# A change to a kernel

A Trainium2 kernel in Tile. Each change is traced through the code before it is run; then its result is given, and at the end why.

## The inputs

From the reference program:

~~~python
D_MODEL = 1024
BATCH = 1
SEQ = 256
DEPTH = 2
N_HEADS = 16
HEAD_DIM = D_MODEL // N_HEADS
N_MIXERS = 2
GRID_W = 64
NA_ROWS = 8
NA_COLS = 16
DIL_GROUPS = ((128, 1), (512, 4), (2048, 16))
N_GROUPS = len(DIL_GROUPS)
BAND_BLOCK = 128
D_FF = -(-8 * D_MODEL // (3 * 256)) * 256
RMS_EPS = 1e-6
NEG_INF = -1e30
N_A_LAYERS = (DEPTH + 1) // 2
N_B_LAYERS = DEPTH // 2
MEM_LEN = 256
EPS = 1e-6
N_NORMS = 8
D_FF_2 = 2816
RW_HEADS = 8
RW_HEAD_DIM = 64
RW_WIDTH = RW_HEADS * RW_HEAD_DIM
RW_DECAY_RANK = 64
RW_AAA_RANK = 64
RW_GATE_RANK = 128
RW_LN_EPS = 64e-5
RW_SIZES = (RW_WIDTH, RW_WIDTH, RW_WIDTH, RW_DECAY_RANK, RW_AAA_RANK, RW_GATE_RANK)
RW_IN = 3 * RW_WIDTH + RW_DECAY_RANK + RW_AAA_RANK + RW_GATE_RANK
RT_HEADS = 4
RT_KEY_DIM = 128
RT_VAL_DIM = 128
RT_WIDTH = RT_HEADS * RT_VAL_DIM
RT_CHUNK = 128
RT_ROPE_BASE = 10000.0
RT_SIZES = (RT_HEADS * RT_KEY_DIM, RT_HEADS * RT_KEY_DIM, RT_WIDTH, RT_WIDTH)
RT_IN = 2 * RT_HEADS * RT_KEY_DIM + 2 * RT_WIDTH
def setup_inputs(seed=0):
    out = dict(first_inputs(seed))
    for name, value in second_inputs(seed + 1).items():
        if name != "x":
            out[name + "_2"] = value
    return out
def setup_inputs(seed=0):
    import zlib
    import numpy as np
    out = dict(_drawn_inputs(seed))
    spreads = {}
    factors = {'mem_norm_g_2': 3.376,
     'rw_w2_2': 3.726,
     'rw_a0_2': 3.626,
     'rw_k_k_2': 2.827,
     'rw_ln_g_2': 6.831,
     'rw_ln_b_2': 6.542,
     'rt_gn_g_2': 6.495,
     'rt_gn_b_2': 6.355,
     'dsa_q_norm_g_2': 6.546,
     'dsa_kv_norm_g_2': 8.0,
     'sc_conv_b_2': 55.553}
    for name, (base, spread) in spreads.items():
        noise = np.random.default_rng([zlib.crc32(name.encode()), seed]).standard_normal(out[name].shape)
        drawn = base * np.exp(spread * noise) if base else spread * noise
        out[name] = __import__('jax').numpy.asarray(drawn.astype(out[name].dtype))
    for name, factor in factors.items():
        out[name] = (out[name] * factor).astype(out[name].dtype)
    return out
~~~

## The kernel

This version passes the check below. Parts that the changes do not touch are left out, as marked.

~~~python
from contextlib import ExitStack
import numpy as np
import concourse.bass as bass
import concourse.tile as tile
from concourse import mybir
from concourse.masks import make_identity
F32 = mybir.dt.float32
F32R = mybir.dt.float32r
BF16 = mybir.dt.bfloat16
AF = mybir.ActivationFunctionType
ALU = mybir.AluOpType
AX = mybir.AxisListType
PSUM = bass.MemoryType.PSUM
P = 128
D = 1024
S = 256
NT = S // P
KT = D // P
FF = 2816
WC = 1024
# ... lines 21 to 28 stand in the diff
def first(f):
    def g(self, *a, **k):
        with self.tc.high_priority():
            return f(self, *a, **k)
# ... lines 33 to 36 left out
class Net:
    def __init__(self, ctx, tc, inputs, arrays):
# ... lines 39 to 42 left out
        self.cst = ent(tc.tile_pool(name="cst", bufs=1))
        self.xp = ent(tc.tile_pool(name="xp", bufs=1))
        self.np_ = ent(tc.tile_pool(name="np", bufs=2))
        self.ap = ent(tc.tile_pool(name="sb", bufs=2))
        self.dr = ent(tc.tile_pool(name="dr", bufs=1, space=bass.MemoryType.DRAM))
        self.ps = ent(tc.tile_pool(name="ps", bufs=2, space=PSUM))
        nc = self.nc
        self.ident = self.cst.tile([P, P], F32, name="ident")
        make_identity(nc, self.ident)
# ... lines 52 to 59 left out
    def t(self, name, *dims, dt=F32):
        n = int(np.prod(dims))
        tag, size, bufs = next(z for z in SLOTS if n <= z[1])
        v = self.ap.tile([P, size], dt, tag=tag, name=name, bufs=bufs)[:, :n]
        if len(dims) == 1:
            return v
        ax = "abcd"[:len(dims)]
        return v.rearrange(f"p ({' '.join(ax)}) -> p {' '.join(ax)}", **dict(zip(ax, dims)))
    def pt(self, tag, name, *dims):
        return self.ps.tile([P, *dims], F32, tag=tag, name=name, bufs=4 if tag == "acc" else 2)
# ... lines 70 to 76 left out
    def blocks(self, name, ws):
        ch, n = [], []
        for w in ws:
            nk = max(i for i in (1, 2, 4, 8) if i * w.shape[1] <= WC)
            ch.append([pk(w, k, nk, slice(0, w.shape[1])) for k in range(0, KT, nk)])
            n.append((w.shape[1], nk))
        it = iter(self.stream(name, sum(ch, [])))
        return [[(next(it), cols, nk) for _ in c] for c, (cols, nk) in zip(ch, n)]
    def split(self, src, cols=D, kt=1):
        nc = self.nc
        n = kt * cols
        raw, h, l = (self.ap.tile([P, WC], dt, tag=t, name=t, bufs=WBUFS[t])[:, :n] for t, dt in (("wr", F32), ("wh", F32R), ("wl", F32R)))
        nc.sync.dma_start(raw, src)
        self.split_to(h, l, raw)
        return (h.rearrange("p (k c) -> p k c", k=kt), l.rearrange("p (k c) -> p k c", k=kt))
    def split_to(self, a, b, src):
        self.nc.scalar.activation(a, src, AF.Copy)
        self.nc.vector.tensor_sub(b, src, a.bitcast(F32))
    def mm3(self, ps, xh, xl, wh, wl, start, stop):
        t = self.nc.tensor
        t.matmul(ps, xh, wh, start=start, stop=False)
        t.matmul(ps, xh, wl, start=False, stop=False)
        t.matmul(ps, xl, wh, start=False, stop=stop)
# ... lines 100 to 112 left out
    def table(self, src, name, *dims):
        t = self.t(name, *dims)
        self.nc.sync.dma_start(t, src)
        return t
    def rstd(self, ss, n, eps, scale=1.0):
# ... lines 118 to 126 left out
    def squares(self, src):
        ss = self.np_.tile([P, 2], F32, tag="ss", name="ss", bufs=6)
# ... lines 129 to 133 left out
    def post_norm(self, tt, acc, gb, scale):
        nc = self.nc
        ss = self.squares(lambda n: acc[n])
        hg = []
        for n in range(2):
            t = self.np_.tile([P, 512], F32, tag="hg", name="hg", bufs=3)
            nc.vector.tensor_mul(t, acc[n], gb[:, n * 512:(n + 1) * 512])
            hg.append(t)
        r = self.rstd(ss, D, EPS, scale)
        for n in range(2):
            xs = self.x[tt][:, n * 512:(n + 1) * 512]
            nc.vector.scalar_tensor_tensor(xs, hg[n], r, xs, op0=ALU.mult, op1=ALU.add)
    def xhalf(self, tt, x=None):
        x = (x or self.x)[tt]
        return lambda n: x[:, n * 512:(n + 1) * 512]
    @first
    def pre_norm(self, tt, gcol, x=None):
        nc = self.nc
        for n in range(2):
            tp = self.pt("tr", "tp", 4, P)
# ... lines 154 to 161 left out
    def pre_norm_full(self, tt, gcol):
        nc = self.nc
        r = self.rstd(self.squares(self.xhalf(tt)), D, EPS)
        dg = self.np_.tile([P, P], F32, tag="dg", name="dg")
        nc.vector.tensor_scalar_mul(dg, self.ident, r)
        for n in range(2):
            tp = self.pt("tr", "tp", 4, P)
            for k in range(4):
                nc.tensor.matmul(tp[:, k, :], self.x[tt][:, (4 * n + k) * P:(4 * n + k + 1) * P], dg, start=True, stop=True)
            t = self.np_.tile([P, 4, P], F32, tag="xg", name="xg")
            nc.vector.tensor_mul(t, tp, gcol[:, 4 * n:4 * n + 4].unsqueeze(2).to_broadcast([P, 4, P]))
            k, c = slice(4 * n, 4 * n + 4), slice(tt * P, tt * P + P)
            self.split_to(self.xh[:, k, c], self.xl[:, k, c], t)
# ... lines 175 to 178 left out
    def rows(self, rs):
        nc = self.nc
        ps = self.pt("tr", "rbp", S)
        for tt in range(NT):
            dg = self.np_.tile([P, P], F32, tag="dg", name="dg")
            nc.vector.tensor_scalar_mul(dg, self.ident, rs[tt])
            nc.tensor.matmul(ps[:, tt * P:(tt + 1) * P], self.ones, dg, start=True, stop=True)
        t = self.t("rb", S)
        nc.scalar.copy(t, ps)
        return t
    def proj_tok(self, w, c0, cn, x=None, skew=False):
        xh, xl = x or (self.xh, self.xl)
        ps = [self.pt("mm", "pt", 512)[:, :cn] for tt in range(NT)]
        nk = w[0][0].shape[1]
        for tt, i in [(t, i) for t in range(NT) for i in range(len(w))] if skew else [(t, i) for i in range(len(w)) for t in range(NT)]:
# ... lines 194 to 199 left out
    def proj_feat(self, w, c0, cn=P, nkt=KT, x=None):
        ps = self.pt("mm", "pf", S)[:cn, :]
        xh, xl = x or (self.xh, self.xl)
        k = 0
        for wh, wl in w:
            for j in range(wh.shape[1]):
                self.mm3(ps, wh[:, j, c0:c0 + cn], wl[:, j, c0:c0 + cn], xh[:, k, :], xl[:, k, :],
                         k == 0, k == nkt - 1)
                k += 1
        return ps
    def tail(self, part, done, early=1, beside=iter(())):
        for tt, k in [(0, 0), (0, 1)] + [(1, k) for k in range(early)] + [(0, 2), (0, 3)]:
            for n in range(2):
                part(k, tt, n)
            next(beside, None)
        done(0)
        for n in range(2):
# ... lines 217 to 223 stand in the diff
        self.out_begun = True
        ws = {}
        def part(i, tt, n):
            t, c, k = slice(tt * P, tt * P + P), slice(n * 512, n * 512 + 512), order[i]
            self.mm3(acc[tt][n], oh[k // 4][:, k % 4, t], ol[k // 4][:, k % 4, t], ws[i][0][:, 0, c], ws[i][1][:, 0, c],
                     i == 0, i == nkt - 1)
        for i in range(nkt):
            ws[i] = self.split(wo[order[i]])
            if i < nkt - 4:
                for tt in range(NT):
                    for n in range(2):
                        part(i, tt, n)
                    next(beside, None)
# ... lines 237 to 243 stand in the diff
            oh = self.ap.tile([P, KT, S], F32R, tag="UV", name="oh", bufs=1)
            r = [[oh[:, 0:4], oh[:, 4:8]]] + r
        return r
    def softmax(self, s, sums):
        nc = self.nc
        rv = self.np_.tile([P, 1], F32, tag="rv", name="rv", bufs=4)
        nc.vector.reciprocal(rv, sums)
        nc.vector.tensor_scalar_mul(s, s, rv)
    def col(self, name):
        return self.np_.tile([P, 1], F32, tag=name, name=name, bufs=6)
    def ph_na(self):
# ... lines 255 to 258 left out
        wo = self.stream("na_o", [pk(inp["na_w_o"][0], i, 1, slice(0, D)) for i in range(8)])
# ... lines 260 to 265 left out
        bias = []
        for tt in range(NT):
            q, k = slice(tt * P, tt * P + P), slice(96 * tt, 96 * tt + 160)
            bias.append(full[:, r[None, k] - r[q, None] + 7, c[q, None], c[None, k]])
        bias = self.dram("na_bias", np.stack(bias, axis=2).reshape(8, 2, P, 320).transpose(0, 2, 1, 3))
        xn = self.dram("x_na", inp["x"][0][NA_ORDER])
        xn = [self.table(xn[tt * P:tt * P + P], "mx", D) for tt in range(NT)]
# ... lines 273 to 275 left out
        oh, ol = self.heads_out(True)
        v = [self.t("v", D) for tt in range(NT)]
        for g in range(2):
            ws = [self.split(*c) for c in wv[g]]
            for tt, ps in enumerate(self.proj_tok(ws, 0, 512, skew=g == 0)):
                nc.scalar.mul(v[tt][:, 512 * g:512 * g + 512], ps, rs[tt])
        self.load_x()
        gb = self.bcast_gain(self.dram("na_gpost", inp["norm_mix_post"][0]))
# ... lines 284 to 287 left out
        work = []
        for j in range(8):
            bt = self.table(bias[j], "bt", 2, 320)
            ws = [self.split(*c) for c in wqk[j]]
            q, k = self.t("q", S), self.t("k", S)
            for t, c, f in ((q, 0, rb8), (k, P, rb)):
                nc.vector.tensor_mul(t, self.proj_feat(ws, c), f)
                for z in work:
                    next(z, None)
            work = work[-1:] + [self.na_heads(j, v, q, k, bt, oh[j // 4][:, j % 4, :], ol[j // 4][:, j % 4, :])]
        for z in work:
            next(z, None)
        self.out_proj(wo, oh, ol, gb, 1.0, beside=work[1])
    def na_heads(self, j, v, q, k, bt, oh, ol):
        nc = self.nc
        ss, pts = {}, []
        for tt in range(NT):
            w = slice(96 * tt, 96 * tt + 160)
            for hh in range(2):
                r = slice(64 * hh, 64 * hh + 64)
                sp = self.pt("acc", "sp", 160)
# ... lines 309 to 311 left out
                sums, nmx = self.col("sums"), self.col("nmx")
# ... lines 313 to 316 left out
        for hh in range(2):
# ... lines 318 to 324 left out
        ot = self.pt("acc" if j < 7 else "mm", "ot", S)
        for kk in range(2):
# ... lines 327 to 332 left out
    def ph_dil(self):
# ... lines 334 to 337 left out
        wo = self.stream("dil_o", [pk(inp["dil_w_o"][0], i, 1, slice(0, D)) for i in range(8)])
# ... lines 339 to 342 left out
        neg = np.float32(-1e30)
        half = lambda g, b: slice(256 + 64 * ((g - 1) ^ b), 320 + 64 * ((g - 1) ^ b))
        for tt in range(NT):
# ... lines 346 to 355 left out
        bias = self.dram("dil_bias", tb)
# ... lines 357 to 362 left out
        for tt in range(NT):
            nc.sync.dma_start(self.x[tt], xd[tt * P:tt * P + P])
        oh, ol = self.heads_out(True)
        work = iter(())
        for j in range(8):
            if j % 2 == 0:
                v = [self.t("v", 3, 256) for tt in range(NT)]
                for i in range(2):
                    ws = [self.split(*c) for c in wv[j + i]]
# ... lines 372 to 384 left out
            for g in range(3):
                ws = [self.split(*c) for c in wqk[3 * j + g]]
# ... lines 387 to 391 left out
            work = self.dil_heads(j, v, q, k, bt, half, oh[j // 4][:, j % 4, :], ol[j // 4][:, j % 4, :])
        next(work)
        gb = self.bcast_gain(self.dram("dil_gpost", inp["norm_mix_post"][1]))
        self.out_proj(wo, oh, ol, gb, 1.0, beside=work)
    def dil_heads(self, j, v, q, k, bt, half, oh, ol):
        nc = self.nc
        ss, pts = {}, {}
        for tt in range(NT):
            tr = slice(tt * P, tt * P + P)
            sp = [self.pt("acc", "sp", 384) for hh in range(2)]
# ... lines 402 to 410 left out
            for hh in range(2):
                s = ss[hh, tt] = self.t("s", 384)
                sums, nmx = self.col("sums"), self.col("nmx")
# ... lines 414 to 418 left out
        for tt in range(NT):
# ... lines 420 to 426 left out
        ot = self.pt("acc" if j < 7 else "mm", "ot", S)
        for tt in range(NT):
# ... lines 429 to 438 left out
    def ffn(self, name, wg, wu, wd, gpre, gpost, scale):
# ... lines 440 to 446 left out
        acc = [[self.pt("acc", "acc", 512) for n in range(2)] for tt in range(NT)]
        hT, ws = {}, {}
# ... lines 449 to 457 left out
        def turn(i, hs):
            hh, hl = hT[i] = [self.t(n, 2, S, dt=F32R) for n in ("hh", "hl")]
            for tt in range(NT):
                t = slice(tt * P, tt * P + P)
                tp = self.pt("tr", "tp", 2, P)
                for k in range(2):
                    nc.tensor.transpose(tp[:, k, :], hs[tt][:, k * P:(k + 1) * P], self.ident)
                self.split_to(hh[:, :, t], hl[:, :, t], tp)
                yield
# ... lines 467 to 481 left out
        gb = self.bcast_gain(self.dram(name + "_gpost", gpost))
# ... lines 483 to 485 left out
    def mem_norm(self):
# ... lines 487 to 490 left out
        for tt in range(NT):
            m = self.table(mem[tt * P:(tt + 1) * P, :], "mx", D)
            ss = self.squares(lambda n: m[:, 512 * n:512 * n + 512])
            nc.vector.tensor_scalar_mul(m, m, self.rstd(ss, D, EPS))
            for n in range(2):
                tp = self.pt("tr", "tp", 4, P)
# ... lines 497 to 508 left out
            kv = self.ap.tile([P, 2, D], F32, tag="UV", name="kv", bufs=1)
# ... lines 510 to 528 left out
        for _ in range(steps):
            next(self.mem[l], None)
    def xattn(self, l):
# ... lines 532 to 534 left out
        wo = self.stream(f"xo{l}", [pk(inp["xa_wo_2"][l], c, 1, slice(0, D)) for c in range(4)])
# ... lines 536 to 540 left out
        gb = self.bcast_gain(self.dram(f"x{l}_gpost", ng[5]))
        oh, ol = ([self.t(n, 4, S, dt=F32R)] for n in ("oh", "ol"))
        rb = self.rows(rs)
        nc.vector.tensor_scalar_mul(rb, rb, 128.0 ** -0.5)
        work = []
        for h in range(4):
            if h % 2 == 0:
                ws = [self.split(*c) for c in wq[h // 2]]
# ... lines 549 to 552 left out
            work = work[-2:] + [self.xa_head(h, q, k, v, oh[0], ol[0])]
        for z in work:
            next(z, None)
        last = (next(z, None) for z in (work[1], work[2], work[2]))
        self.out_proj(wo, oh, ol, gb, 1.0, beside=last, early=1)
    def xa_head(self, h, q, k, v, oh, ol):
        nc = self.nc
        ss = []
        for tt in range(NT):
            sp = self.pt("acc", "sp", S)
            nc.tensor.matmul(sp, q[:, tt * P:(tt + 1) * P], k[:, h, :], start=True, stop=True)
            sums, nmx = self.col("sums"), self.col("nmx")
# ... lines 565 to 570 left out
        pt = self.pt("tr", "ptp", 2, S)
        for tt in range(NT):
            for kk in range(2):
                nc.tensor.transpose(pt[:, kk, tt * P:(tt + 1) * P], ss[tt][:, kk * P:(kk + 1) * P], self.ident)
        pts = self.t("pts", 2, S)
        nc.scalar.copy(pts, pt)
        yield
        ot = self.pt("acc" if h < 2 else "mm", "ot", S)
        for kk in range(2):
            nc.tensor.matmul(ot, v[:, kk, P * h:P * h + P], pts[:, kk, :], start=kk == 0, stop=kk == 1)
        self.split_to(oh[:, h, :], ol[:, h, :], ot)
# ... lines 582 to 585 left out
    def ph_ev(self):
# ... lines 587 to 594 left out
        wb = self.blocks("ev_in", [np.concatenate([w[:, a:a + n] for a, n in c], axis=1) for c in cols])
        wo = self.stream("ev_o", [pk(inp["ev_w_out_2"][0], i, 1, slice(0, D)) for i in range(8)])
        col = lambda a: a.reshape(-1, P).T
        pf = self.dram("ev_pf", np.concatenate([col(inp[n][0]) for n in (
# ... lines 599 to 613 left out
        acc = lambda name, *dims: self.pt("acc", name, *dims)
        pft = self.small(pf, "pft", 50)
        self.new_xT()
        for tt in range(NT):
# ... lines 618 to 620 left out
        w2t = self.table(w2a, "w2t", 512)
        mskt = self.table(msk, "mskt", P)
        rstt = self.table(rst, "rstt", S)
        neg = self.np_.tile([P, 22], F32, name="neg", bufs=1)
        nc.vector.tensor_scalar(neg[:, 0:14], mu, -1.0, 1.0, ALU.mult, ALU.add)
        nc.vector.tensor_scalar_mul(neg[:, 14:18], k_k, -1.0)
        nc.vector.tensor_scalar(neg[:, 18:22], k_a, -1.0, 1.0, ALU.mult, ALU.add)
        def mix(ps, i, out):
# ... lines 629 to 635 stand in the diff
        mix(self.proj_feat(ws, 0), 12, wa)
        mix(self.proj_feat(ws, P), 13, sgx)
        nc.scalar.activation(sgx, sgx, AF.Sigmoid)
        nc.scalar.activation(wa[0:64, :], wa[0:64, :], AF.Tanh)
        cs, av = self.t("cs", 4, S), self.t("av", 4, S)
        for j in range(4):
            f = slice(P * j, P * j + P)
            ps = acc("zps", S)
            nc.tensor.matmul(ps, w2t[0:64, f], wa[0:64, :], start=True, stop=True)
            sg = self.t("sg", S)
            nc.scalar.activation(sg, ps, AF.Sigmoid, bias=w0[:, j:j + 1])
            nc.vector.tensor_tensor_scan(cs[:, j, :], rstt, sg, 0.0, op0=ALU.mult, op1=ALU.add)
            ps = acc("aps", S)
            nc.tensor.matmul(ps, w2t[64:128, f], wa[64:128, :], start=True, stop=True)
            nc.scalar.activation(av[:, j, :], ps, AF.Sigmoid, bias=a0[:, j:j + 1])
        ar, bkT = [], []
        UV = self.ap.tile([P, 4, 512], F32, tag="UV", name="UV", bufs=1)
        A = self.ap.tile([P, 4, 8, P], F32, tag="A", name="A", bufs=1)
# ... lines 654 to 667 stand in the diff
            nc.scalar.activation(Pi, cs[:, j, :], AF.Exp, scale=C)
# ... lines 669 to 674 stand in the diff
            nc.vector.tensor_scalar_max(ssm, ss, 1e-24)
            nc.vector.reciprocal(ssm, ssm)
            nk = self.t("nk", S)
            nc.scalar.mul(nk, k, neg[:, 14 + j:15 + j])
            ar.append(self.t("ar", 4, 2, 64))
            nc.vector.tensor_mul(ar[j][:, :, 0, :], c4(nk), Pp[:, :, 0:64])
            nc.vector.tensor_mul(ar[j][:, :, 1, :], c4(r), Pp[:, :, 1:65])
# ... lines 682 to 685 left out
            nc.vector.tensor_mul(bk[:, :, 0, :], c4(nk), c4(ssm))
            ka = self.t("ka", S)
            nc.scalar.activation(ka, av[:, j, :], AF.Identity, scale=one(k_a), bias=neg[:, 18 + j:19 + j])
# ... lines 689 to 694 stand in the diff
            nc.scalar.activation(bv[:, j, :], bv[:, j, :], AF.Identity, bias=one(ln_b))
            for hh in range(2):
                ps = acc("Aps", 4, P)
                q = slice(64 * hh, 64 * hh + 64)
                for c in range(4):
                    nc.tensor.matmul(ps[:, c, :], bk[q, c].rearrange("p a b -> p (a b)"),
                                     ar[j][q, c].rearrange("p a b -> p (a b)"), start=True, stop=True)
                nc.vector.tensor_mul(A[:, :, 2 * j + hh, :], ps, mskt[:, None, :].to_broadcast([P, 4, P]))
            tp = self.pt("tr", "bktp", 4, P)
            for c in range(4):
                nc.tensor.transpose(tp[:, c, :], bk[:, c].rearrange("p a b -> p (a b)"), self.ident)
            bkT.append(self.t("bkT", 4, P))
            nc.scalar.copy(bkT[j], tp)
            tp = self.pt("tr", "vtp", NT, P)
            for tt in range(NT):
# ... lines 710 to 726 stand in the diff
            b = slice(32 * q, 32 * q + 32)
            nc.gpsimd.memset(Th[64 * q:64 * q + 64].rearrange("p i j -> p (i j)")[:, 16 * q::33], 1.0)
            nc.vector.transpose(Aw[b], Av[b, :, b].rearrange("p h t -> p t h"))
            nc.scalar.copy(Aw[64 + 32 * q:96 + 32 * q], Aw[b])
        for u in range(31):
# ... lines 732 to 742 stand in the diff
        for q in range(2):
            b = slice(32 * q, 32 * q + 32)
# ... lines 745 to 751 stand in the diff
            ps = self.pt("acc", "G1ps", 16, 32)
            for hc in range(16):
                nc.tensor.matmul(ps[32:64, hc, :], Av[0:32, 16 * hf + hc, 32:64], T1[:, :, 16 * hf + hc], start=True, stop=True)
            nc.scalar.copy(G1[32:64, 16 * hf:16 * hf + 16, :], ps[32:64])
        yield
        for hf in range(2):
            ps = self.pt("acc", "T21ps", 16, 32)
            for hc in range(16):
                n = 16 * hf + hc
                nc.tensor.matmul(ps[0:32, hc, :], G1[32:64, n, :], Av[32:64, n, 32:64], start=True, stop=True)
            nc.scalar.copy(Av[0:32, 16 * hf:16 * hf + 16, 32:64], ps[0:32])
# ... lines 763 to 790 stand in the diff
                for h, j, q, f in hs:
                    nc.tensor.matmul(sp[q, j, :], bkT[j][:, c, q], UV[:, c, f], start=True, stop=True)
                Sn = self.t("St", 4, 64)
                pc = PC[:, :, c:c + 1].to_broadcast([P, 4, 64])
                if c:
                    nc.vector.tensor_add(Sn, sp, St)
# ... lines 797 to 802 stand in the diff
            for h, j, q, f in hs:
                even = c and h % 2 == 0
                nc.tensor.matmul(Y[:, h, :], A[:, c, h, 64:128], UV[:, c, f], start=True, stop=not even)
                if c:
                    nc.tensor.matmul(Y[:, h, :] if even else Y2[:, j, :], ar[j][q, c, 1, :], St[q, j, :], start=not even, stop=True)
            if c % 2 == 0:
                ys = self.t("ys", 8, 64)
                t = slice(tt * P, tt * P + P)
                gt = self.pt(bank(0), "gt", 4, P)
                for j in range(4):
                    nc.tensor.matmul(gt[:, j, :], g2t[:, P * j:P * j + P], sgx[:, t], start=True, stop=True)
                gl, gbv = self.t("gl", 4, P), self.t("gbv", 4, P)
                nc.vector.tensor_mul(gl, gt, ln_g.unsqueeze(2).to_broadcast([P, 4, P]))
                nc.vector.tensor_mul(gbv, gt, bv[:, :, t])
            nc.scalar.copy(ys[o], Y)
            if c:
                ye = ys[o].rearrange("p (j a) d -> p j a d", a=2)[:, :, 1, :]
# ... lines 820 to 834 stand in the diff
        mn, vr = st[:, 0:nh, 0], st[:, 0:nh, 1]
        bc = lambda z: z.unsqueeze(2).to_broadcast([P, nh, n])
        nc.vector.reduce_sum(mn, y, axis=AX.X)
        nc.vector.tensor_scalar_mul(mn, mn, 1.0 / n)
        yc, sq = self.t("yc", nh, n), self.t("ysq", nh, n)
        nc.vector.tensor_sub(yc, y, bc(mn))
        nc.scalar.activation(sq, yc, AF.Square)
        nc.vector.reduce_sum(vr, sq, axis=AX.X)
        nc.vector.tensor_scalar(vr, vr, 1.0 / n, eps, ALU.mult, ALU.add)
        nc.gpsimd.tensor_tensor(vr, vr, self.mhalf[:, 0:1].to_broadcast([P, nh]), op=ALU.pow)
        nc.vector.tensor_mul(yc, yc, bc(vr))
        return yc.rearrange("p h d -> p (h d)")
    def turn(self, y):
        tp = self.pt("tr", "gtp", 4, P)
        for k in range(4):
            self.nc.tensor.transpose(tp[:, k, :], y[:, k * P:(k + 1) * P], self.ident)
        return tp
    def ret(self, wb, trig, dec, gn_g, gn_b):
        nc = self.nc
        trigt = self.table(trig.rearrange("p (a s) -> p a s", a=2), "trigt", 2, S)
        dt = self.table(dec.rearrange("h p s -> p h s"), "dec", 4, S)
        vr = self.t("vr", NT, 512)
        ps = [self.pt("mm", "pt", 512) for tt in range(NT)]
        for i, c in enumerate(wb[0]):
            wh, wl = self.split(*c)
# ... lines 860 to 864 left out
            yield False
        for tt in range(NT):
            nc.scalar.copy(vr[:, tt, :], ps[tt])
        ro = self.t("ro", NT, 512)
        def scores(h, q, k):
            sc = []
            for jt in range(NT):
                n = S - P * jt
                ps = self.pt("acc", "rs", S)[:, :n]
                nc.tensor.matmul(ps, k[:, jt * P:(jt + 1) * P], q[:, jt * P:], start=True, stop=True)
                st = self.t("rst", S)
                nc.vector.tensor_mul(st[:, :n], ps, dt[:, h, :n])
                sc.append(st)
            yield
            f = slice(P * h, P * h + P)
            o = self.pt("acc", "ro", NT, P)
            nc.tensor.matmul(o[:, 0, :], sc[0][:, 0:P], vr[:, 0, f], start=True, stop=True)
# ... lines 882 to 888 stand in the diff
            for i in range(2):
                a, b = self.t("ra", S), self.t("rb", S)
                ps = self.proj_feat(ws, P * i)
                with self.tc.high_priority():
                    nc.scalar.copy(a, ps)
                    nc.scalar.copy(b[0:64, :], a[64:128, :])
                    nc.scalar.copy(b[64:128, :], a[0:64, :])
                    nc.vector.tensor_mul(a, a, trigt[:, 0, :])
                    nc.gpsimd.tensor_mul(b, b, trigt[:, 1, :])
# ... lines 898 to 912 stand in the diff
        for tt in range(NT):
            t = slice(tt * P, tt * P + P)
            tp = self.turn(yc[tt])
            yf = self.t("ryf", 4, P)
            for k in range(4):
                nc.scalar.activation(yf[:, k, :], tp[:, k, :], AF.Identity, scale=gn_g[:, k:k + 1], bias=gn_b[:, k:k + 1])
            nc.vector.tensor_mul(yf, yf, sg[:, :, t])
            self.split_to(oh[:, :, t], ol[:, :, t], yf)
            yield True
    def ph_od(self):
# ... lines 923 to 928 left out
        wo = self.stream("od_o", [pk(inp["od_w_out_2"][0], i, 1, slice(0, D)) for i in range(8)])
        wuq = self.dram("od_uq", pk(inp["dsa_w_uq_2"][0].reshape(256, 512), 0, 2, slice(0, 512)))
        wqi = self.dram("od_qi", pk(inp["dsa_w_qi_2"][0].reshape(256, 512), 0, 2, slice(0, 512)))
        wuk = self.dram("od_uk", inp["dsa_w_uk_2"][0].reshape(4, P, P).transpose(1, 0, 2))
        wuv = self.dram("od_uv", inp["dsa_w_uv_2"][0].transpose(1, 0, 2))
# ... lines 934 to 940 left out
        wds = [self.split(*c) for c in wd]
# ... lines 942 to 945 left out
        qi = self.table(wqi.rearrange("p (k c) -> p k c", k=2), "qi", 2, 512)
        uq = self.table(wuq.rearrange("p (k c) -> p k c", k=2), "uq", 2, 512)
        cqT, kT, ck = self.t("cqT", 2, S), self.t("kT", 2, S), self.t("ck", NT, P)
        wi = self.np_.tile([P, NT, 8], F32, name="wi", bufs=1)
        for tt, ps in enumerate(self.proj_tok(wds, 0, 456, skew=True)):
            t = slice(tt * P, tt * P + P)
            pd = self.t("pd", 512)
            nc.scalar.mul(pd[:, :456], ps, rs[tt])
            nc.vector.tensor_scalar_mul(wi[:, tt, :], pd[:, 448:456], 512.0 ** -0.5)
            nc.scalar.copy(pd[:, 448:512], pd[:, 384:448])
            for a, n, dst in ((0, 256, pd[:, 0:256]), (256, 128, ck[:, tt, :])):
                ss = self.col("sums")
                junk = self.np_.tile([P, 512], BF16, tag="junk", name="junk", bufs=1)
                nc.scalar.activation(junk[:, :n], pd[:, a:a + n], AF.Square, accum_out=ss)
                nc.vector.scalar_tensor_tensor(dst, pd[:, a:a + n], self.rstd(ss, n, EPS), gqk[:, a:a + n], op0=ALU.mult, op1=ALU.mult)
            tp = self.pt("tr", "tp", 4, P)
            for i, src in enumerate((pd[:, 0:128], pd[:, 128:256], ck[:, tt, :], pd[:, 384:512])):
                nc.tensor.transpose(tp[:, i, :], src, self.ident)
            nc.vector.tensor_copy(cqT[:, :, t], tp[:, 0:2, :])
            nc.vector.tensor_copy(kT[:, :, t], tp[:, 2:4, :])
# ... lines 966 to 980 stand in the diff
            t = slice(tt * P, tt * P + P)
            cz.append(self.t("cz", S)[:, :n])
            nc.gpsimd.memset(cz[tt], 0.0)
            nc.gpsimd.affine_select(out=cz[tt], in_=cz[tt], compare_op=ALU.is_ge, fill=-1e30, base=tt * P,
                                    pattern=[[-1, n]], channel_multiplier=1)
            sc.append(self.t("sc", S)[:, :n])
            for h in range(8):
                r = slice(64 * (h % 2), 64 * (h % 2) + 64)
                ps = self.pt("acc", "ips", S)[:, :n]
                nc.tensor.matmul(ps, qiT[r, h // 2, t], kiT[r, :n], start=True, stop=True)
# ... lines 991 to 1047 stand in the diff
            ws = [self.split(*c) for c in wc[2 * f]]
# ... lines 1049 to 1054 stand in the diff
            nc.vector.scalar_tensor_tensor(y, u[:, 1:S + 1], cwt[:, f, 1:2], y, op0=ALU.mult, op1=ALU.add)
            nc.vector.scalar_tensor_tensor(y, u[:, 0:S], cwt[:, f, 0:1], y, op0=ALU.mult, op1=ALU.add)
            nc.vector.tensor_mul(y, y, rb)
            yield
            ws = [self.split(*c) for c in wc[2 * f + 1]]
            nc.vector.tensor_mul(y, self.proj_feat(ws, 0), y)
            self.split_to(oh[:, f, :], ol[:, f, :], y)
            yield
    def load_x(self, order=DIL_ORDER):
        xin = self.dram("x", self.inp["x"][0] if order is None else self.inp["x"][0][order])
        for tt in range(NT):
            self.nc.sync.dma_start(self.x[tt], xin[tt * P:tt * P + P])
    def run(self, out, phases):
        nc = self.nc
        yout = out.rearrange("(t p) d -> t p d", p=P)
        self.x = [self.xp.tile([P, D], F32, tag=f"x{tt}", name="x") for tt in range(NT)]
        if phases[0] != "na":
            self.load_x(None if "dil" not in phases else DIL_ORDER)
        for ph in phases:
            getattr(self, "ph_" + ph)()
# ... lines 1075 to 1081 stand in the diff
                 i["norm_ffn_pre"][0], i["norm_ffn_post"][0], 1.0)
    def ph_f1(self):
        i = self.inp
        self.ffn("f1", i["ffn_w_gate"][1], i["ffn_w_up"][1], i["ffn_w_down"][1],
# ... lines 1086 to 1099 left out
def kernel(**inputs):
    import concourse.bacc as _bacc
    from concourse.bass_utils import run_bass_kernel_spmd as _run
# ... lines 1103 to 1111 left out
~~~

## The check

Each version is built for the chip and then run in the instruction-level simulator with its race detector on. The run must end, and the outputs must be finite and agree with the reference within bounds. A version can fail by a data race, a semaphore race, a deadlock, NaN or inf, wrong values, a read of memory that it has not written, or a refusal by the build. The simulator fills memory that was never written with NaN and refuses most reads of bytes that still belong to an earlier tile. Tile gives a tile its slot at its first write; tiles of one tag take their slots in the order in which the code first writes them, while other ready work may be reordered; a deadlock over slots is found when the kernel is built. The race detector takes semaphore waits and drains, with what follows from them, as order. Queue order serves between TensorE's matmuls and transposes, except in the row-tile case below; on another engine it does not order a compute instruction's write after an earlier compute instruction's read, whatever the distance. It also counts as data races, when nothing orders them, two engines on one PSUM bank and 32-partition quadrant, reads included; two matmuls from different row tiles of one tiling mode into one bank and quadrant; and two Pool instructions in which different Q7 cores both read or both write the same 16 partitions, the cores being counted from each operand's start partition. A wait on an engine's compute instruction covers its earlier compute instructions. Most reads of SBUF or PSUM bytes last written under another tensor's name are refused, padding included.

## Change 1, to the kernel above

~~~diff
--- before.py
+++ after.py
@@ -21,8 +21,6 @@
 EPS = 1e-6
 SLOTS = (("t1", 260, 15), ("t2", 512, 14), ("t4", 1024, 8))
 FILL = {"na": "0", "f0": "0", "dil": "0", "f1": "0", "g00": "0", "ev": "011", "xa0": "1", "g01": "1", "g10": "1", "od": "1"}
-TS = 7
-TW = 3
 WBUFS = {"wr": 3, "wh": 5, "wl": 5}
 TOK = np.arange(S).reshape(4, 4, 4, 4)
 NA_ORDER, DIL_ORDER = TOK.transpose(1, 2, 0, 3).reshape(S), TOK.transpose(3, 2, 0, 1).reshape(S)
@@ -217,7 +215,7 @@
             for k in range(early, 4):
                 part(k, 1, n)
         done(1)
-    def out_proj(self, wo, oh, ol, gb, scale, order=None, beside=iter(()), early=1):
+    def out_proj(self, wo, oh, ol, gb, scale, order=None, beside=iter(()), early=1, late=None):
         nkt = 4 * len(oh)
         acc = [[self.pt("acc", "oacc", 512) for n in range(2)] for tt in range(NT)]
         order = order or list(range(nkt))
@@ -237,7 +235,7 @@
             if i == nkt - 5:
                 for _ in beside:
                     pass
-        self.tail(lambda k, tt, n: part(nkt - 4 + k, tt, n), lambda tt: self.post_norm(tt, acc[tt], gb, scale), early, beside)
+        self.tail(lambda k, tt, n: part(nkt - 4 + k, tt, n), lambda tt: self.post_norm(tt, acc[tt], gb, scale), early, late or beside)
     def heads_out(self, own=False):
         r = [[self.t(n, 4, S, dt=F32R) for _ in range(2)] for n in ("oh", "ol")[own:]]
         if own:
@@ -629,7 +627,7 @@
             p, q = self.t("pp", S + 1), self.t("mixq", S)
             nc.gpsimd.memset(p[:, 0:1], 0.0)
             nc.scalar.copy(p[:, 1:], ps)
-            nc.scalar.mul(q, ps, neg[:, i:i + 1])
+            nc.vector.tensor_scalar_mul(q, p[:, 1:], neg[:, i:i + 1])
             nc.vector.scalar_tensor_tensor(out, p[:, 0:S], mu[:, i:i + 1], q, op0=ALU.mult, op1=ALU.add)
         ws = [self.split(*c) for c in wb[0]]
         wa, sgx = self.t("wa", S), self.t("sgx", S)
@@ -654,14 +652,8 @@
         PC = self.np_.tile([P, 4, 4], F32, name="PC", bufs=1)
         bv = self.t("bv", 4, S)
         c4 = lambda t: t.rearrange("p (c t) -> p c t", c=4)
-        for j in range(4):
+        def factors(j, r, k, v):
             one = lambda a: a[:, j:j + 1]
-            ws = [self.split(*c) for c in wb[1 + 2 * j]]
-            r, k, v = self.t("r", S), self.t("k", S), self.t("v", S)
-            mix(self.proj_feat(ws, P), 4 + j, k)
-            mix(self.proj_feat(ws, 0), j, r)
-            ws = [self.split(*c) for c in wb[2 + 2 * j]]
-            mix(self.proj_feat(ws, 0), 8 + j, v)
             Pp, Pi = self.t("Pp", 4, 65), self.t("Pi", S)
             nc.gpsimd.memset(Pp[:, :, 0:1], 1.0)
             nc.scalar.activation(Pp[:, :, 1:65], c4(cs[:, j, :]), AF.Exp, scale=-C)
@@ -669,6 +661,7 @@
             nc.gpsimd.tensor_copy(PC[:, j, :], Pp[:, :, 64])
             sq = self.t("sq", S)
             nc.scalar.activation(sq, k, AF.Square, scale=one(k_k))
+            yield
             ss = acc("ss", S)
             nc.tensor.matmul(ss, self.blk, sq, start=True, stop=True)
             ssm = self.t("ssm", S)
@@ -689,6 +682,8 @@
             nc.vector.tensor_mul(k, k, ka)
             nc.gpsimd.tensor_mul(bk[:, :, 1, :], c4(k), c4(Pi))
             nc.vector.scalar_tensor_tensor(k, r, one(r_k), k, op0=ALU.mult, op1=ALU.mult)
+            yield
+            yield
             bs = acc("bs", S)
             nc.tensor.matmul(bs, self.blk, k, start=True, stop=True)
             nc.vector.tensor_mul(bv[:, j, :], bs, v)
@@ -710,17 +705,48 @@
                 nc.tensor.transpose(tp[:, tt, :], v[:, tt * P:(tt + 1) * P], self.ident)
             for half in range(2):
                 nc.scalar.copy(UV[64:128, :, P * j:P * j + P].rearrange("p (a b) f -> p a b f", a=2)[:, :, half, :], tp[64 * half:64 * half + 64])
+        work = iter(())
+        for j in range(4):
+            r, k, v = self.t("r", S), self.t("k", S), self.t("v", S)
+            for i, (t, c, m) in enumerate(((k, P, 4), (r, 0, 0), (v, 0, 8))):
+                if i != 1:
+                    ws = [self.split(*c_) for c_ in wb[1 + 2 * j + i // 2]]
+                mix(self.proj_feat(ws, c), m + j, t)
+                next(work, None)
+            for _ in work:
+                pass
+            work = factors(j, r, k, v)
         self.out_begun = False
         main = self.rwkv(A, UV, ar, bkT, PC, bv, sgx, g2, ln_g, ln_b)
         for lead in self.ret(wb[9:], trig, dec, gn_g, gn_b):
-            if lead:
-                next(main, None)
+            next(main if lead else work, None)
         gb = self.bcast_gain(self.dram("ev_gpost", ng[3]))
         (oh, ol), (rh, rl) = self.rw_o, self.ret_o
-        self.out_proj(wo, (oh, rh), (ol, rl), gb, 1.0, order=[4, 5, 6, 7, 0, 1, 2, 3], beside=main, early=0)
+        def late():
+            for _ in range(3):
+                yield
+            yield from self.rw_last
+        self.out_proj(wo, (oh, rh), (ol, rl), gb, 1.0, order=[4, 5, 6, 7, 0, 1, 2, 3], beside=main, early=0, late=late())
     def rwkv(self, A, UV, ar, bkT, PC, bv, sgx, g2, ln_g, ln_b):
         nc = self.nc
         Av = A.rearrange("p c h t -> p (c h) t")
+        hs = [(h, h // 2, slice(64 * (h % 2), 64 * (h % 2) + 64), slice(64 * h, 64 * h + 64)) for h in range(8)]
+        aT = []
+        def early():
+            for c in range(4):
+                X = self.pt("acc", "X", 512)[0:64]
+                for h, j, q, f in hs:
+                    nc.tensor.matmul(X[:, f], A[64:128, c, h, 0:64], UV[64:128, c, f], start=True, stop=True)
+                nc.scalar.copy(UV[0:64, c, :], X)
+                yield
+            for j in range(4):
+                tp = self.pt("tr", "atp", 3, P)[0:64]
+                for c in range(3):
+                    nc.tensor.transpose(tp[:, c, :], ar[j][:, c + 1, 0, :], self.ident)
+                aT.append(self.t("aT", 3, P))
+                nc.scalar.copy(aT[j][0:64], tp)
+                yield
+        pre = early()
         Aw, Th, Tw = self.t("Aw", 32, 32), self.t("Th", 32, 16), self.t("Tw", 32, 32)
         nc.gpsimd.memset(Th, 0.0)
         for q in range(2):
@@ -732,11 +758,14 @@
             m, n = 31 - u, u // 2 + 1
             pr = self.t("pr", m, n)
             i = nc.vector.tensor_mul(pr, Aw[:, u + 1:, u:u + 1].to_broadcast([P, m, n]), Th[:, u:u + 1, 0:n].to_broadcast([P, m, n]))
-            if u % TS == 0 and u:
+            if u % 4 == 0 and u:
                 self.tc.keep_in_program_order(i)
             nc.vector.tensor_add(Th[:, u + 1:, 0:n], Th[:, u + 1:, 0:n], pr)
-            if u % TS == TS - 1:
+            if u % 4 == 3:
+                next(pre, None)
                 yield
+        for _ in pre:
+            pass
         w3 = Tw[0:64]
         for q in range(2):
             nc.scalar.copy(w3.rearrange("p i (j z) -> p i j z", z=2)[:, :, :, q], Th[64 * q:64 * q + 64])
@@ -745,7 +774,7 @@
             nc.vector.transpose(Av[b, :, b].rearrange("p h t -> p t h"), w3[b])
         T1 = self.t("T1", D)[0:32, :].rearrange("p (j h) -> p j h", j=32)
         nc.vector.transpose(T1, w3[0:32].rearrange("p i j -> p j i"))
-        for _ in range(TW):
+        for _ in range(3):
             yield
         G1 = self.t("G1", 32, 32)
         for hf in range(2):
@@ -763,28 +792,39 @@
         g2t = self.table(g2, "g2t", 512)
         oh, ol = self.rw_o = [self.t(n, 4, S, dt=F32R) for n in ("oh", "ol")]
         yield
-        St = None
         bank = lambda i: ("mm", "tr")[i] if self.out_begun else "acc"
-        hs = [(h, h // 2, slice(64 * (h % 2), 64 * (h % 2) + 64), slice(64 * h, 64 * h + 64)) for h in range(8)]
-        for c in range(4):
-            X = self.pt(bank(0), "X", 512)[0:64]
-            X2 = self.pt(bank(1), "X2", 4, 64)[0:64] if c else None
-            for h, j, q, f in hs:
-                odd = c and h % 2
-                nc.tensor.matmul(X[:, f], A[64:128, c, h, 0:64], UV[64:128, c, f], start=True, stop=not odd)
-                if c:
-                    nc.tensor.matmul(X[:, f] if odd else X2[:, j, :], ar[j][q, c, 0, :], St[q, j, :], start=not odd, stop=True)
-            Xs = self.t("Xs", 512)
-            nc.scalar.copy(Xs[0:64, :], X)
-            if c:
-                xe = Xs[0:64, :].rearrange("p (j a f) -> p j a f", j=4, a=2)[:, :, 0, :]
-                nc.vector.tensor_add(xe, X2, xe)
-            yield
+        def by_T(c):
             U = self.pt(bank(0), "U", 512)[0:64]
             for h, j, q, f in hs:
-                nc.tensor.matmul(U[:, f], A[0:64, c, h, 0:64], Xs[0:64, f], start=True, stop=True)
+                nc.tensor.matmul(U[:, f], A[0:64, c, h, 0:64], UV[0:64, c, f], start=True, stop=True)
             nc.scalar.copy(UV[0:64, c, :], U)
+        by_T(0)
+        for j in range(4):
+            ps = self.pt(bank(1), "Ta", 3, 64)
+            for c in range(3):
+                for hh in range(2):
+                    q = slice(64 * hh, 64 * hh + 64)
+                    nc.tensor.matmul(ps[q, c, :], aT[j][0:64, c, q], A[0:64, c + 1, 2 * j + hh, 0:64], start=True, stop=True)
+            nc.vector.tensor_copy(ar[j][:, 1:4, 0, :], ps)
+        yield
+        def close(yc, gl, gbv, t):
+            tp = self.turn(yc)
+            nc.vector.tensor_mul(gl, gl, tp)
+            nc.vector.tensor_add(gl, gl, gbv)
+            self.split_to(oh[:, :, t], ol[:, :, t], gl)
             yield
+        St, done = None, iter(())
+        for c in range(4):
+            if c == 3:
+                next(done)
+            if c:
+                U = [self.pt(bank(i), "U", 4, 64)[0:64] for i in range(2)]
+                for h, j, q, f in hs:
+                    nc.tensor.matmul(U[h % 2][:, j, :], ar[j][q, c, 0, :], St[q, j, :], start=True, stop=True)
+                for i in range(2):
+                    u = UV[0:64, c, :].rearrange("p (j a f) -> p j a f", j=4, a=2)[:, :, i, :]
+                    nc.vector.tensor_add(u, u, U[i])
+                yield
             Sn = None
             if c < 3:
                 sp = self.pt(bank(0), "Sp", 4, 64)
@@ -797,6 +837,7 @@
                     nc.vector.tensor_mul(Sn, Sn, pc)
                 else:
                     nc.vector.tensor_mul(Sn, sp, pc)
+                by_T(c + 1)
             tt, o = c // 2, slice(64 * (c % 2), 64 * (c % 2) + 64)
             Y = self.pt(bank(0), "Y", 8, 64)[o]
             Y2 = self.pt(bank(1), "Y2", 4, 64)[o] if c else None
@@ -820,15 +861,9 @@
                 nc.vector.tensor_add(ye, Y2, ye)
             St = Sn
             if c % 2:
-                yc = self.group_norm(ys, 8, 64, 64e-5)
+                done = close(self.group_norm(ys, 8, 64, 64e-5), gl, gbv, t)
             yield
-            if c % 2:
-                if c == 3:
-                    yield
-                tp = self.turn(yc)
-                nc.vector.tensor_mul(gl, gl, tp)
-                nc.vector.tensor_add(gl, gl, gbv)
-                self.split_to(oh[:, :, t], ol[:, :, t], gl)
+        self.rw_last = done
     def group_norm(self, y, nh, n, eps):
         nc = self.nc
         st = self.np_.tile([P, 8, 2], F32, tag="gs", name="gs", bufs=2)
@@ -882,7 +917,7 @@
             nc.tensor.matmul(o[:, 1, :], sc[0][:, P:], vr[:, 0, f], start=True, stop=False)
             nc.tensor.matmul(o[:, 1, :], sc[1][:, 0:P], vr[:, 1, f], start=False, stop=True)
             nc.scalar.copy(ro[:, :, f], o)
-        last = iter(())
+        last = []
         for h in range(4):
             ws = [self.split(*c) for c in wb[1 + h]]
             qk = []
@@ -898,15 +933,17 @@
                     nc.gpsimd.tensor_add(a, a, b)
                 qk.append(a)
                 yield True
-                next(last, None)
-            last = scores(h, *qk)
+                for z in last:
+                    next(z, None)
+            last = last[-1:] + [scores(h, *qk)]
         sg = self.t("sgT", 4, S)
         for i in range(2):
             ws = [self.split(*c) for c in wb[5 + i]]
             for k in range(2):
                 nc.scalar.activation(sg[:, 2 * i + k, :], self.proj_feat(ws, P * k), AF.Silu)
                 yield True
-                next(last, None)
+                for z in last:
+                    next(z, None)
                 if 2 * i + k == 1:
                     yc = [self.group_norm(ro[:, tt, :].rearrange("p (h d) -> p h d", h=4), 4, P, EPS) for tt in range(NT)]
         oh, ol = self.ret_o = [self.t(n, 4, S, dt=F32R) for n in ("roh", "rol")]
@@ -966,15 +1003,17 @@
         ckT, kiT = kT[:, 0, :], kT[:, 1, :]
         oh, ol = self.heads_out()
         conv = self.conv(wc, cwt, self.rows(rs), oh[1], ol[1])
-        qT, qiT = self.t("qT", 4, S), self.t("qiT", 4, S)
-        for wt, dst in ((qi, qiT), (uq, qT)):
+        for _ in range(4):
+            next(conv)
+        def queries(wt, name):
+            dst = self.t(name, 4, S)
             for f in range(4):
                 ps = self.pt("acc", "qps", S)
                 for k in range(2):
                     nc.tensor.matmul(ps, wt[:, k, f * P:f * P + P], cqT[:, k, :], start=k == 0, stop=k == 1)
                 nc.scalar.copy(dst[:, f, :], ps)
-        uk = self.table(wuk, "uk", 4, P)
-        uv = self.table(wuv, "uv", 8, 64)
+            return dst
+        qiT = queries(qi, "qiT")
         cz, sc, add = [], [], []
         for tt in range(NT):
             n = (tt + 1) * P
@@ -991,57 +1030,74 @@
                 rl = self.t("rl", S)[:, :n]
                 nc.scalar.activation(rl, ps, AF.Relu)
                 nc.vector.scalar_tensor_tensor(sc[tt], rl, wi[:, tt, h:h + 1], cz[tt] if h == 0 else sc[tt], op0=ALU.mult, op1=ALU.add)
-            next(conv)
+            if tt == 0:
+                qT = queries(uq, "qT")
+            else:
+                next(conv)
+        uk = self.table(wuk, "uk", 4, P)
+        uv = self.table(wuv, "uv", 8, 64)
         for i in range(8):
             for tt in range(NT):
                 m8 = self.np_.tile([P, 8], F32, tag="m8", name="m8", bufs=4)
                 nc.vector.max(m8, sc[tt])
                 nc.vector.match_replace(sc[tt], m8, sc[tt], -3e38)
-            if i % 4 == 3:
-                next(conv)
         for tt in range(NT):
             add.append(self.t("am", S)[:, :sc[tt].shape[1]])
             nc.vector.tensor_scalar(add[tt], sc[tt], -2e38, -1e30, ALU.is_gt, ALU.mult)
             nc.vector.tensor_tensor(add[tt], add[tt], cz[tt], op=ALU.min)
+        ql = []
         for j in range(4):
-            ql, pts = [], []
+            ql.append(self.t("ql", 2, S))
             for hh in range(2):
                 r = slice(64 * hh, 64 * hh + 64)
                 ps = self.pt("acc", "lps", S)
                 nc.tensor.matmul(ps, uk[r, j, :], qT[r, j, :], start=True, stop=True)
-                ql.append(self.t("ql", S))
-                nc.scalar.mul(ql[hh], ps, 0.125)
-            for hh in range(2):
-                pt = self.pt("tr", "ptp", 2, S)
-                for tt in range(NT):
-                    n = (tt + 1) * P
-                    t = slice(tt * P, tt * P + P)
-                    sp = self.pt("acc", "sp", S)[:, :n]
-                    nc.tensor.matmul(sp, ql[hh][:, t], ckT[:, :n], start=True, stop=True)
-                    s = self.t("s", S)[:, :n]
-                    sums, nmx = self.col("sums"), self.col("nmx")
-                    nc.vector.tensor_tensor_reduce(s, sp, add[tt], -1.0, 3e38, ALU.add, ALU.min, nmx)
-                    nc.scalar.activation(s, s, AF.Exp, bias=nmx, scale=-1.0, accum_out=sums)
-                    self.softmax(s, sums)
-                    for kk in range(tt + 1):
-                        nc.tensor.transpose(pt[:, kk, t], s[:, kk * P:(kk + 1) * P], self.ident)
-                pts.append(self.t("pts", 2, S))
-                nc.scalar.copy(pts[hh][:, 0, :], pt[:, 0, :])
-                nc.scalar.copy(pts[hh][:, 1, P:], pt[:, 1, P:])
-            ols = []
-            for hh in range(2):
-                ps = self.pt("acc", "olp", S)
-                nc.tensor.matmul(ps, ck[:, 0, :], pts[hh][:, 0, :], start=True, stop=False)
-                nc.tensor.matmul(ps[:, P:], ck[:, 1, :], pts[hh][:, 1, P:], start=False, stop=True)
-                ols.append(self.t("ols", S))
-                nc.scalar.copy(ols[hh], ps)
-            ot = self.pt("acc", "ot", S)
-            for hh in range(2):
-                nc.tensor.matmul(ot[64 * hh:64 * hh + 64, :], uv[:, 2 * j + hh, :], ols[hh], start=True, stop=True)
-            self.split_to(oh[0][:, j, :], ol[0][:, j, :], ot)
+                nc.scalar.mul(ql[j][:, hh, :], ps, 0.125)
+        for _ in range(3):
+            next(conv)
+        work = []
+        for j in range(4):
+            work.append(self.od_heads(j, ql[j], ckT, ck, add, uv, oh[0][:, j, :], ol[0][:, j, :]))
+            for z in work:
+                next(z, None)
             next(conv)
         gb = self.bcast_gain(self.dram("od_gpost", ng[3]))
-        self.out_proj(wo, oh, ol, gb, 1.0, order=[4, 5, 6, 7, 0, 1, 2, 3])
+        last = (next(work[i], None) for i in (1, 2, 3, 2, 3, 3))
+        self.out_proj(wo, oh, ol, gb, 1.0, order=[4, 5, 6, 7, 0, 1, 2, 3], beside=last)
+    def od_heads(self, j, ql, ckT, ck, add, uv, oh, ol):
+        nc = self.nc
+        ss, pts, ols = {}, [], []
+        for hh in range(2):
+            for tt in range(NT):
+                n = (tt + 1) * P
+                sp = self.pt("acc", "sp", S)[:, :n]
+                nc.tensor.matmul(sp, ql[:, hh, tt * P:tt * P + P], ckT[:, :n], start=True, stop=True)
+                s = ss[hh, tt] = self.t("s", S)[:, :n]
+                sums, nmx = self.col("sums"), self.col("nmx")
+                nc.vector.tensor_tensor_reduce(s, sp, add[tt], -1.0, 3e38, ALU.add, ALU.min, nmx)
+                nc.scalar.activation(s, s, AF.Exp, bias=nmx, scale=-1.0, accum_out=sums)
+                self.softmax(s, sums)
+        yield
+        for hh in range(2):
+            pt = self.pt("tr", "ptp", 2, S)
+            for tt in range(NT):
+                for kk in range(tt + 1):
+                    nc.tensor.transpose(pt[:, kk, tt * P:(tt + 1) * P], ss[hh, tt][:, kk * P:(kk + 1) * P], self.ident)
+            pts.append(self.t("pts", 2, S))
+            nc.scalar.copy(pts[hh][:, 0, :], pt[:, 0, :])
+            nc.scalar.copy(pts[hh][:, 1, P:], pt[:, 1, P:])
+        yield
+        for hh in range(2):
+            ps = self.pt("acc" if j < 2 else "mm", "olp", S)
+            nc.tensor.matmul(ps, ck[:, 0, :], pts[hh][:, 0, :], start=True, stop=False)
+            nc.tensor.matmul(ps[:, P:], ck[:, 1, :], pts[hh][:, 1, P:], start=False, stop=True)
+            ols.append(self.t("ols", S))
+            nc.scalar.copy(ols[hh], ps)
+        yield
+        ot = self.pt("acc" if j < 1 else "mm", "ot", S)
+        for hh in range(2):
+            nc.tensor.matmul(ot[64 * hh:64 * hh + 64, :], uv[:, 2 * j + hh, :], ols[hh], start=True, stop=True)
+        self.split_to(oh, ol, ot)
     def conv(self, wc, cwt, rb, oh, ol):
         nc = self.nc
         for f in range(4):
@@ -1049,6 +1105,7 @@
             u, hs, gc, y = self.t("u", S + 2), self.t("hs", S), self.t("gcv", S), self.t("y", S)
             nc.gpsimd.memset(u[:, 0:2], 0.0)
             nc.vector.tensor_mul(hs, self.proj_feat(ws, 0), rb)
+            yield
             nc.vector.tensor_mul(gc, self.proj_feat(ws, P), rb)
             nc.vector.tensor_mul(u[:, 2:], hs, gc)
             nc.scalar.activation(y, u[:, 2:], AF.Identity, bias=cwt[:, f, 3:4], scale=cwt[:, f, 2:3])
@@ -1075,7 +1132,8 @@
             for l in FILL.get(ph, ""):
                 self.fill(int(l))
         for tt in range(NT):
-            nc.sync.dma_start(yout[tt], self.x[tt])
+            for n in range(2):
+                nc.sync.dma_start(yout[tt][:, n * 512:n * 512 + 512], self.xhalf(tt)(n))
     def ph_f0(self):
         i = self.inp
         self.ffn("f0", i["ffn_w_gate"][0], i["ffn_w_up"][0], i["ffn_w_down"][0],
~~~

### Trace

1. The diff, in order.
 - Constants: `TS` and `TW` go; the loops now use 4 and 3.
 - `out_proj`/`tail`: a `late` generator may replace `beside` in the tail.
 - `mix`: `q` is made on VectorE from `p` in SBUF, no longer from PSUM.
 - The ev projection loop: `factors(j,...)` is a generator run beside the next `j`, and for `j`=3 beside `ret`. Tags t1, t2, acc, tr.
 - `rwkv`: `early()` (X into `UV[0:64]`, `aT` in t2), `by_T`, `Ta` into `ar`, two `U` banks, a deferred `close`.
 - `ret`: `last` becomes a list.
 - `ph_od`/`od_heads`/`conv`: queries reordered, four pipelined heads, one more conv yield.
 - `run`: the output DMA goes out in halves.

2. `mix`. `p[:, 1:]` has S elements, written by `nc.scalar.copy(p[:, 1:], ps)` before the multiply. All operands are in SBUF, and the value is the same. This closes.

3. `factors` against its driver. It has three yields, so four `next` calls finish it. For `j`<3 it gets three, then `for _ in work` drains it before `work` is rebound. For `j`=3, `ret` yields `False` once per chunk of `wb[9]`; `ps` is 512 wide, so `nk`=2 and there are KT/2 = 4 chunks. The fourth call runs to the end, before the first `next(main)`. Thus `ar`, `bkT`, `UV[64:128]`, `A` and `bv` are complete in program order before `rwkv` starts. During those calls `ret` holds both "mm" banks; `factors` as printed uses acc and tr only.
 The indices agree: `wb[1 + 2*j + i//2]` at i=0 and 2, with columns P, 0, 0 and mix indices 4+j, j, 8+j, as before.

4. t1 (15 slots) while `factors(j)` meets `mix` of j+1. At the stage after the first yield: `sgx`, `mskt`, r, k, v, next k, next r, `Pp`, `Pi`, `sq`, `ssm`, `nk`, `ka` = 13. `pp` and `mixq` are dead by then. `Pp` is 4*65 = 260, still t1. Lines 682 to 685 are left out; the printed count fits.

5. `early` and the algebra. The removed code formed X = A·V + a·S and then U from `A[0:64]`. Now `UV[0:64, c]` first holds A·V, `by_T(c)` multiplies by the inverse, and `Ta` forms `sum_t aT[t,d] * A[t,t']`, replacing `ar[j][:, 1:4, 0, :]`. `aT[:, c]` comes from chunk c+1 and meets `A[0:64, c + 1, ...]`, so indices match. The later matmul of new `ar` with `St` adds the missing T·a·S.
 c=0: no state, `by_T(0)` suffices, then `by_T(1)`. c=1: `U` added to `UV[0:64, 1]`, then `by_T(2)`. c=3: `by_T(3)` ran at c=2. The view `(j a f)` with `[:, :, i, :]` is head 2j+i, which is `U[h % 2][:, j, :]`.
 `early` reads `A[64:128]`; the printed inversion writes rows 0 to 63. `pre` has 8 yields; the u loop takes 7 (u=3,...,27) and `for _ in pre` finishes it, ahead of the inverse being written back.

6. Row tiles. Does a bank mix row tiles? Even heads read partitions 0:64 and go to `U[0]`, odd ones 64:128 to `U[1]`: separate tiles. `Ta` contracts rows 0:64 only, with outputs at column tiles 0 and 64. `X` contracts rows 64:128 only, `by_T` rows 0:64 only. The Trainium skill's page on PSUM makes different row tiles into one bank the hazard; none meet here. Each group is one `start=True, stop=True` matmul, so a cleared `has_written` bit loses no sum.

7. t2 (14 slots), the tight place. `ar` 4, `bkT` 4, `aT` 4 (384 elements). Main's u loop ends in call 8. `trigt`'s last use precedes that call, so `aT[3]` makes 12 + `Th` = 13.
 After the tenth True, `ret` runs two `group_norm`s: `yc0`, `sq0` bring 14; then `sq0` dies, `yc1` is 14, `sq1` is the fifteenth. In plain program order this is over. Is it a cycle? An `aT` is freed by the `Ta` matmuls of call 13. These need `aT`, `A` inverted through G1 and T21 (t4, acc), and acc banks. Between `sq1` and `Ta` nothing on that chain first-writes a t2 tile: `g2t`, `ryf` and `sq1` are on other chains, and the "tr" banks held by a waiting `yf` are not used by `Ta`, whose `bank(1)` is acc before `out_begun`. The t4 tag has room for G1: dt and vr are done with by then, and the two `kv` tiles of `mem_kv`, bv, ro, T1, sgT, G1 is at most 7 of 8. Only ready work moves ahead of the blocked square; the wait ends and `sq1`, `g2t` and `ryf` follow in order. It costs time, and no cycle is seen, though this rests on the scheduler reordering that far.

8. t2 in the c loop. At c=2 the deferred `close` keeps `yc`, `gl`, `gbv` of tt=0: 4 `ar` + 4 `bkT` + `g2t` + 3 + new gl, gbv, ys = 15. But `bkT` is last read by `Sp` of c=2, before those, so 11 remain. At c=1: `ar` 4, `bkT` 4, `g2t`, gl, gbv, ys, yc = 13, then `sq` after `ys` dies. This closes.

9. `close`, `late` and the tail. Calls on `main` from `ret`: 14, made of 7 + 3 + G1 + (T21, g2t) + (by_T(0), Ta) + c=0. `out_proj` offers 8 calls, then drains at i=3, so c=1 to 3 end and `self.rw_last` is set. `next(done)` at c=3 writes tt=0 of `oh`, before tail parts (0,0). The tail has 4 calls with early=0: three empty yields, and the fourth runs the second `close`, after part (0,3) and before the first tt=1 part. Every read of `oh` follows its write.
 Banks in that phase: `Y` and `gt` take two "mm"; `Y2` or the two `U` use "tr" and "mm"; `sp` is consumed before `by_T`. No more than two of a tag are held.

10. `ret`'s `last`. Each `scores` needs two calls. s0 ends in h=1, s3 at the second `sg` step, and the `group_norm` of `ro` comes after those calls. Complete.

11. `ph_od`, conv calls: 3 yields × 4 = 12; calls 4 + 1 + 3 + 4 = 12. The last reaches the yield after `split_to` of f=3, so no StopIteration and `oh[1]` is full.
 Heads: after j=3, head 0 has run 4 stages, heads 1, 2, 3 have 3, 2, 1; `last` gives them 1, 2, 3. `out_proj` drains this by i=3 and reads `oh[0]` only from i=4. Late `olp` (j≥2) and `ot` (j≥1) use "mm", so they never ask for the acc banks held by `oacc`.
 t1 peak at j=2: rb, ck, two `add`, two `ols`, four `s`, conv u, hs, gc, y = 14 of 15. t2: kT, uv, four `ql`, up to four `pts` = 10. t4: qi, uq, qiT, qT, oh[1], ol[1] = 6. `pts[hh][:, 1, :P]` stays unwritten and is not read, since `olp` takes `1, P:`.

12. Output halves: `xhalf(tt)(n)` is the same 512 columns as the destination slice. This closes.

13. Weighing. The riskiest new access is the t2 demand of 15 in step 7; the `Ta` matmuls, which need no t2 tile, release `aT` and close it. Should the builder not reach them, the fault would be a slot deadlock. Races, values and uninitialised reads found no printed support. The forecast is a pass.

Verdict before the run: it passes the check (chance of passing: 76 in 100).

### Result

The version passed the check.

## Why change 1 passed

A near version read memory that it had not written, or went out of bounds:

~~~text
RuntimeError: Attempt to read data for sbuf tensor oh_11454 (id: 2057) accessed memory that's potentially conflicting with
  - vr_10557 (line 61, 
~~~

From that version to this one:

~~~diff
--- before.py
+++ after.py
@@ -724,5 +724,5 @@
         (oh, ol), (rh, rl) = self.rw_o, self.ret_o
         def late():
-            for _ in range(4):
+            for _ in range(3):
                 yield
             yield from self.rw_last
~~~

The narrowest place is the last half of `oh`. `self.split_to(oh[:, :, t], ol[:, :, t], gl)` for the second token tile sits in the second `close`, which the change stores unrun: `done = close(...)`, then `self.rw_last = done`. Only `late` can start it, through `yield from self.rw_last`, and only `tail` advances `late`, through `late or beside`.

With `early=0`, `tail` walks `[(0, 0), (0, 1)]` and `[(0, 2), (0, 3)]`: four `next(beside, None)` calls, and none in the loop over `part(k, 1, n)`. With `range(3)` the first three calls meet empty yields. The fourth runs `close` through `split_to`, before any second-tile `part` reads `oh`. The first `close` is run by `next(done)` at `c == 3`, while the `next(beside, None)` calls in the loop of `out_proj` advance `main`.

With `range(4)` all four calls are spent on empty yields, so the second `close` never starts and columns 128 to 255 of `oh` are never written. The message names a read of `oh_11454` on memory conflicting with `vr_10557`. Both tiles hold 1024 elements, so both take the tag "t4"; likely the slot still held `vr` bytes, and the reader is likely a second-tile `part` matmul. The deciding rule, from the code and the message: for most reads of SBUF or PSUM, bytes must be written under their own name before they are read.

On a chip. No chip run of this version is shown, and a pass in the simulator leaves that open.

The trace in hindsight. The cause was reached. Step 9 decided it: "three empty yields, and the fourth runs the second `close`" is the exact count that the near version breaks, though step 13 ranked the t2 demand of step 7 as riskier. Recounted: 14 calls from `ret`, 15 tiles of t2 at `sq1`, 12 yields and 12 calls of `conv`. Step 7 rested on the scheduler reordering work; the pass settles that the build found no deadlock. Step 4's t1 count rested partly on left-out lines, and the pass shows that the build found slots.

To carry over. When a change moves a tile's write into a generator that another loop advances, count that loop's `next` calls against the yields ahead of the write, and check that the write is reached before the first read.
